# A change to a kernel

A Trainium2 kernel in Tile for eight cores. Each change is traced through the code before it is run; then its result is given, and at the end why.

## The inputs

From the reference program:

~~~python
D_MODEL = 1024
BATCH = 1
SEQ = 1024
DEPTH = 1
CHUNK = 64
QBLOCK = 128
MIX_WIDTH = D_MODEL
DIFF_HEADS = 4
DIFF_DH = 64
DIFF_VD = 2 * DIFF_DH
FOX_HEADS = 8
FOX_DH = 64
ROPE_THETA = 500000.0
ROPE_DIM = DIFF_DH // 4
D_FF = ((8 * D_MODEL // 3 + 255) // 256) * 256
EPS = 1e-5
NEG = -1e30
DIFF_QK_W = DIFF_HEADS * 2 * DIFF_DH
DIFF_V_W = DIFF_HEADS * DIFF_VD
FOX_W = FOX_HEADS * FOX_DH
PROJ_W = 2 * DIFF_QK_W + DIFF_V_W + 3 * FOX_W + FOX_HEADS
SPLITS = (DIFF_QK_W,
          2 * DIFF_QK_W,
          2 * DIFF_QK_W + DIFF_V_W,
          2 * DIFF_QK_W + DIFF_V_W + FOX_W,
          2 * DIFF_QK_W + DIFF_V_W + 2 * FOX_W,
          2 * DIFF_QK_W + DIFF_V_W + 3 * FOX_W)
MIX_WIDTH_2 = D_MODEL
CONV_A_WIDTH = D_MODEL // 4
CONV_A_K = 3
CONV_B_WIDTH = D_MODEL // 4
CONV_B_K = 31
SB_HEAD_DIM = 64
SB_HEADS = (MIX_WIDTH_2 - CONV_A_WIDTH - CONV_B_WIDTH) // SB_HEAD_DIM
SB_WIDTH = SB_HEADS * SB_HEAD_DIM
SB_BLOCK = 128
D_FF_2 = 4 * D_MODEL
def setup_float32(seed=0):
    out = dict(first_inputs(seed))
    for name, value in second_inputs(seed + 1).items():
        if name != "x":
            out[name + "_2"] = value
    return out
def setup_float32(seed=0):
    import zlib
    import numpy as np
    out = dict(_drawn_inputs(seed))
    spreads = {}
    factors = {'lam_q2': 2.773,
     'subln_g': 3.939,
     'norm2_g': 3.525,
     'g_attn_2': 3.025,
     'b_conv_b_2': 22.937,
     'ln_b_g_2': 64.0,
     'ln_b_b_2': 64.0,
     'g_ffn_2': 11.287,
     'g_final_2': 8.032}
    for name, (base, spread) in spreads.items():
        noise = np.random.default_rng([zlib.crc32(name.encode()), seed]).standard_normal(out[name].shape)
        drawn = base * np.exp(spread * noise) if base else spread * noise
        out[name] = __import__('jax').numpy.asarray(drawn.astype(out[name].dtype))
    for name, factor in factors.items():
        out[name] = (out[name] * factor).astype(out[name].dtype)
    return out
def setup_inputs():
    return {k: jnp.asarray(v).astype(jnp.bfloat16) for k, v in setup_float32(0).items()}
~~~

## The kernel

This version passes the check below. Parts that the changes do not touch are left out, as marked.

~~~python
import contextlib
import struct
import ml_dtypes
import numpy as np
import concourse.bass as bass
from concourse import mybir
AX = ("core_a", "core_b", "hbm")
A = mybir.AluOpType
F = mybir.ActivationFunctionType
BF = mybir.dt.bfloat16
F32 = mybir.dt.float32
HF = mybir.dt.float16
GROUPS = [list(range(8))]
NEG = -1e30
WARM0, WARM1, WARM2, WARM3, WARM4, WARM5 = 4, 12, 6, 6, 1, 1
def input_shard_spec():
    return {
        "x": (None, AX, None),
        "w_gate": (None, None, AX),
        "w_up": (None, None, AX),
        "w_down": (None, AX, None),
        "w_ff1_2": (None, None, AX),
        "w_ff2_2": (None, AX, None),
    }
# ... lines 25 to 47 left out
def _const_later():
    s2, s = np.arange(8)[:, None], np.arange(1024)[None, :]
    return np.where(s2 > s // 128, -1.0, 0.0).astype(np.float16)
# ... lines 51 to 67 left out
def kernel(tc, ins, outs):
    with contextlib.ExitStack() as st:
        st.enter_context(tc.manual_schedule())
        _kernel(tc, ins, outs, st)
def _kernel(tc, ins, outs, st):
# ... lines 73 to 84 left out
    def ps(shape=(128, 512), dt=F32):
        return pp.tile(list(shape), dt, name="ps", tag="ps")
    def fill(ap, word):
        return ap.bitcast(F32), struct.unpack("<f", struct.pack("<I", word))[0]
    hT1 = pool.tile([128, 8, 8, 128], HF, name="hT1")
    h2T = pool.tile([128, 2, 8, 8, 64], HF, name="h2T")
    rD = pool.tile([128, 8, 128], HF, name="rD")
    rF = pool.tile([128, 8, 64], HF, name="rF")
    rC = pool.tile([128, 8, 64], HF, name="rC")
    rO = pool.tile([128, 8, 64], HF, name="rO")
    rA = pool.tile([128, 2, 8, 64], F32, name="rA")
    h4T = h2T[:].rearrange("p a r c t -> p a (r c t)").bitcast(BF).rearrange("p a (r c t) -> p a r c t", r=8, c=8)
    x2T = hT1[:].rearrange("p r c t -> p (r c t)").bitcast(BF).rearrange("p (a r c t) -> p a r c t", a=2, r=8, c=8)
    rs = [pool.tile([128, 8, 512], BF, name="rs%d" % h) for h in range(2)]
    xs = s1.tile([128, 1024], BF, name="xs")
    for k, eng in enumerate((nc.sync, nc.scalar)):
        eng.dma_start(out=xs[:, 512 * k : 512 * k + 512], in_=ins["x"][0, :, 512 * k : 512 * k + 512])
    cb = pool.tile([128, 10 * 128 + 96], BF, name="cb")
# ... lines 103 to 109 left out
    eps1 = pool.tile([128, 4], F32, name="eps1")
# ... lines 111 to 114 left out
    warm = pool.tile([128, 1], F32, name="warm")
    nc.scalar.activation(warm[:], e5, F.Sqrt)
    prm = pool.tile([56, 128], BF, name="prm")
    def load_g(k):
        n = ("norm1_g", "norm2_g", "normf_g", "g_attn_2", "g_ffn_2", "g_final_2")[k]
        src = ins[n][:] if len(ins[n].shape) == 1 else ins[n][0]
        nc.sync.dma_start(out=prm[8 * k : 8 * k + 8, :], in_=src.rearrange("(c p) -> c p", p=128))
    rope = s1.tile([128, 2, 2, 512], HF, name="rope")
# ... lines 123 to 128 left out
    wqk = pool.tile([128, 8, 256], BF, name="wqk", tag="wqk")
    wv = pool.tile([128, 8, 193], BF, name="wv", tag="wv")
# ... lines 131 to 142 left out
    )
    def xchg(dst, src, sem, **kw):
        inc = cc.remote_dma_broadcast_einops(dst, src, remote_sem=cc.sems[sem], **kw)
        cc.wait_inc(cc.sems[sem], inc, acquire=[dst])
    QdT = s1.tile([128, 8, 2, 64], HF, name="QdT")
    KdT = s1.tile([128, 8, 2, 64], HF, name="KdT")
    QfT = s1.tile([128, 8, 2, 64], HF, name="QfT")
    KfT = s1.tile([128, 8, 2, 64], HF, name="KfT")
    V = s1.tile([128, 8, 194], HF, name="V")
    wcr = s1.tile([35, 32], BF, name="wcr")
# ... lines 153 to 159 left out
    pre = s1.tile([128, 8], F32, name="pre")
    nc.gpsimd.memset(pre[:, 0:1], 0.0)
    c3 = s1.tile([128, 8, 3], HF, name="c3")
    nc.gpsimd.memset(c3[:, :, 2], 1.0)
    def bc(c, n, k=8):
        return c.unsqueeze(2).to_broadcast([128, k, n])
    def warmup(n):
        if n:
            w = ps()
            for _ in range(n):
                nc.tensor.matmul(w[:], lhsT=ident, rhs=cb[:, 0:512], start=True, stop=True)
    identh = pool.tile([128, 128], HF, name="identh")
    gcol1 = pool.tile([128, 8], F32, name="gcol1")
    g1 = gcol1[:]
    sq0 = s1.tile([128, 1024], BF, name="sq0")
    ss0 = pool.tile([128, 2], F32, name="ss0")
# ... lines 176 to 180 left out
    r0 = pool.tile([128, 1], F32, name="r0")
# ... lines 182 to 185 left out
    hx = s1.tile([128, 1024], HF, name="hx")
# ... lines 187 to 193 left out
    for h in range(2):
        hs = wk.tile([128, 8, 64], HF, name="hs", tag="hs")
# ... lines 196 to 200 left out
    cf = pool.tile([128, 256], F32, name="cf")
    tri, onesf = cf[:, 0:128], cf[:, 128:256]
    rows = s1.tile([1, 128 + 768 + 256 + 8], BF, name="rows")
# ... lines 204 to 213 left out
    brow = pool.tile([1, 32], BF, name="brow")
# ... lines 215 to 219 left out
    xT = pool.tile([128, 8, 128], F32, name="xT", tag="xT")
# ... lines 221 to 225 left out
    def project(h):
# ... lines 227 to 229 left out
        ra = s1.tile([128, 512], HF, name="ra", tag="ra", bufs=2)
        rb = s1.tile([128, 512], HF, name="rb", tag="rb", bufs=2)
# ... lines 232 to 243 left out
    fgc = s1.tile([128, 8], F32, name="fgc")
    def vproj(j, lo, n):
        pv = ps((128, 4, 128))
        for i in range(4):
            for c in range(8):
                nc.tensor.matmul(
                    pv[:, i, 0:n], lhsT=hT1[:, 4 * j + i, c, :], rhs=wv[:, c, lo : lo + n], start=c == 0, stop=c == 7
                )
        r = slice(4 * j, 4 * j + 4)
        nc.vector.tensor_copy(fgc[:, r], pv[:, :, 64])
        nc.scalar.copy(V[:, r, 129:193], pv[:, :, 0:64])
    pvd = [None]
    def vdiff(b):
        if b % 4 == 0:
            pvd[0] = ps((128, 4, 128))
        pv = pvd[0]
        for c in range(8):
            nc.tensor.matmul(
                pv[:, b % 4, :], lhsT=hT1[:, b, c, :], rhs=wv[:, c, 0:128], start=c == 0, stop=c == 7
            )
        if b % 4 == 3:
            nc.scalar.copy(V[:, b - 3 : b + 1, 0:128], pv[:])
    class Att:
        def __init__(self, n, QT, KT, rows, mask, maskt, vlo, vn, osend):
            self.rows, self.mask, self.maskt, self.vlo, self.vn, self.osend = rows, mask, maskt, vlo, vn, osend
            self.Q, self.K = (t[:].rearrange("p r a t -> p (r a t)") for t in (QT, KT))
            self.mx = s1.tile([128, 8, 2], F32, name="mx" + n)
            self.nm = s1.tile([128, 8, 4], BF, name="nm" + n)
            self.PT = [s1.tile([128, 4 * g + 4, 512], HF, name="PT%d%s" % (g, n), tag="PT%d" % g) for g in range(2)]
# ... lines 273 to 285 left out
        def rowmax(self, g):
            r = slice(4 * g, 4 * g + 4)
            nc.vector.tensor_tensor(out=self.nm[:, r, 3], in0=self.mx[:, r, 0], in1=self.mx[:, r, g], op=A.min)
        def maxrow(self, g):
            pm = ps()
            w = self.rows
            for k in range(4):
                nc.tensor.matmul(
                    pm[0:w, k * 128 : k * 128 + 128], lhsT=self.nm[:, 4 * g + k, 4 - w : 4], rhs=ident, start=True, stop=True
                )
            nc.scalar.copy(self.Q[64 : 64 + w, g * 512 : g * 512 + 512], pm[0:w, :])
        def probs(self, g, kts):
            for kt in kts:
                t0, t1 = max(kt * 128, g * 512), g * 512 + 512
                diag = kt >= 4 * g
                p = ps()
                nc.tensor.matmul(
                    p[:, 0 : t1 - t0], lhsT=self.K[:, kt * 128 : kt * 128 + 128], rhs=self.Q[:, t0:t1], start=True, stop=not diag
                )
                if diag:
                    nc.tensor.matmul(p[:, 0:128], lhsT=ident, rhs=self.maskt, start=False, stop=True)
                nc.scalar.activation(self.PT[g][:, kt, t0 - g * 512 : 512], p[:, 0 : t1 - t0], F.Exp)
        def values(self, qt, on_act):
# ... lines 309 to 315 left out
            rd = s1.tile([128, 1], F32, name="rd", tag="rd", bufs=4)
            nc.vector.reciprocal(rd[:], o[:, vn : vn + 1])
            if on_act:
                nc.scalar.activation(self.osend[:, qt, :], o[:, 0:vn], F.Copy, scale=rd[:])
            else:
                nc.vector.tensor_scalar(out=self.osend[:, qt, :], in0=o[:, 0:vn], scalar1=rd[:], scalar2=None, op0=A.mult)
            return rd
    oD = s1.tile([128, 8, 128], HF, name="oD")
    oF = s1.tile([128, 8, 64], HF, name="oF")
# ... lines 325 to 328 left out
    onesr = pool.tile([1, 128], BF, name="onesr")
    nc.gpsimd.memset(onesr[:], 1.0)
    gcol = pool.tile([128, 48], F32, name="gcol")
    g2, gf, ga2, gff, gfin = (gcol[:, 8 * k : 8 * k + 8] for k in range(1, 6))
    gfa = pool.tile([128, 8], F32, name="gfa")
    lams = pool.tile([1, 4], F32, name="lams")
    lamb = pool.tile([128, 2], F32, name="lamb")
    neglam, negbf = lamb[:, 0:1], lamb[:, 1:2]
    project(0)
    lamt = s1.tile([1, 128], F32, name="lamt")
    nc.vector.tensor_copy(lams[:, 3:4], rows[:, 1152:1153])
    nc.vector.tensor_tensor(out=lamt[:], in0=rows[:, 896:1024], in1=rows[:, 1024:1152], op=A.mult)
    nc.vector.tensor_reduce(
        out=lams[:, 0:2], in_=lamt[:].rearrange("o (a b) -> o a b", a=2), op=A.add, axis=mybir.AxisListType.X
    )
    project(1)
# ... lines 345 to 348 left out
    wo = pool.tile([128, 8, 1024], BF, name="wo", tag="wo")
    wg = pool.tile([128, 8, 512], BF, name="wg", tag="wff1")
    wu = pool.tile([128, 8, 352], BF, name="wu")
    wd = pool.tile([128, 3, 1024], BF, name="wd")
# ... lines 353 to 361 left out
    sp = s1.tile([128, 8], F32, name="sp")
# ... lines 363 to 366 left out
    nc.vector.tensor_tensor_scan(
        out=pre[:, 1:8], data0=onesf[:, 0:7], data1=sp[:, 0:7], initial=0.0, op0=A.mult, op1=A.add
    )
    ad.scores(3)
# ... lines 371 to 381 left out
    for g in range(2):
        pk = ps()
        for k in range(4):
            nc.tensor.matmul(pk[0:3, k * 128 : k * 128 + 128], lhsT=c3[:, 4 * g + k, :], rhs=ident, start=True, stop=True)
        nc.scalar.copy(af.K[64:67, g * 512 : g * 512 + 512], pk[0:3, :])
    vdiff(2)
    ad.scores(6)
# ... lines 389 to 391 left out
    nc.vector.tensor_tensor(out=lams[:, 2:3], in0=lams[:, 1:2], in1=lams[:, 0:1], op=A.subtract)
    nc.vector.tensor_scalar(out=lams[:, 2:3], in0=lams[:, 2:3], scalar1=-0.2, scalar2=None, op0=A.add)
    vdiff(3)
    af.scores(0)
# ... lines 396 to 429 left out
    subg = pool.tile([128, 128], F32, name="subg")
# ... lines 431 to 438 left out
    od = pool.tile([128, 4, 128], F32, name="od")
    nc.vector.scalar_tensor_tensor(
        out=od[:], in0=rDv[:, :, 1, :], scalar=neglam, in1=rDv[:, :, 0, :], op0=A.mult, op1=A.add
    )
    sqd = pool.tile([128, 4, 128], F32, name="sqd")
    nc.vector.tensor_tensor(out=sqd[:], in0=od[:], in1=od[:], op=A.mult)
    ssd = pool.tile([128, 4], F32, name="ssd")
    nc.vector.tensor_reduce(out=ssd[:], in_=sqd[:], op=A.add, axis=mybir.AxisListType.X)
    nc.vector.tensor_scalar(out=ssd[:], in0=ssd[:], scalar1=1.0 / 128, scalar2=1e-5, op0=A.mult, op1=A.add)
    nc.gpsimd.tensor_tensor(out=ssd[:], in0=ssd[:], in1=mhalf.to_broadcast([128, 4]), op=A.pow)
    mix = pool.tile([128, 4, 128], HF, name="mix")
# ... lines 450 to 454 left out
    for h in range(4):
        nc.vector.scalar_tensor_tensor(
            out=mix[:, h, :], in0=od[:, h, :], scalar=ssd[:, h : h + 1], in1=subg[:], op0=A.mult, op1=A.mult
        )
    warmup(WARM0 + 2)
    wi2 = ins["w_in_2"][0].rearrange("(c p) n -> p c n", p=128)
    w2b = pool.tile([128, 8, 256], BF, name="w2b", tag="wqk")
    w2qk, w2c = w2b[:, :, 0:128], w2b[:, :, 128:256]
    w2v = pool.tile([128, 8, 193], BF, name="w2v", tag="wv")
# ... lines 464 to 471 left out
    def out_proj(w, first, second, between, after, ptag):
        mT = pool.tile([128, 8, 128], HF, name=ptag, tag=ptag)
        base, b2 = 0, 4
        pos = [[ps((128, 4, 64)) for q in range(2)] for h in range(2)]
        def part(h, b):
            for q in range(2):
                for m in range(4):
                    for k in range(b, b + 4):
                        nc.tensor.matmul(
                            pos[h][q][:, m, :], lhsT=w[:, k, (4 * q + m) * 128 : (4 * q + m) * 128 + 128],
                            rhs=mT[:, k, h * 64 : h * 64 + 64], start=k == base and m == 0, stop=k == b2 + 3 and m == 3,
                        )
                if b == b2:
                    after(h, q, pos[h][q])
        def turn(aps, b):
            pt = ps((128, 4, 128), HF)
            for k, ap in enumerate(aps):
                nc.tensor.transpose(pt[:, k, :], ap, identh)
            nc.vector.tensor_copy(mT[:, b : b + 4], pt[:])
        turn(first, base)
        warmup(2)
        part(0, base)
        if between is None:
            part(1, base)
            turn(second, b2)
        else:
            turn(second, b2)
            between(0)
            part(1, base)
        part(0, b2)
        if between is not None:
            between(1)
        part(1, b2)
    def squares(v, tag="sqh"):
        sq = wk.tile([128, 8, 64], BF, name="sqh", tag=tag)
        nc.scalar.activation(sq[:], v, F.Square)
        return sq
    def colsum(sq, w=None):
        pn = ps()
        for c in range(8):
            nc.tensor.matmul(pn[:, 0:64], lhsT=ones_d if w is None else w[:, c, :], rhs=sq[:, c, :], start=c == 0, stop=c == 7)
        return pn
    def rstd_of(src, eps=None):
        r = wk.tile([128, 64], F32, name="rstd", tag="rstd", bufs=4)
        if eps is None:
            nc.scalar.activation(r[:], src, F.Sqrt)
        else:
            nc.scalar.activation(r[:], src, F.Sqrt, bias=eps)
        nc.vector.reciprocal(r[:], r[:])
        return r
    def scaled(v, g):
        xg = wk.tile([128, 8, 64], F32, name="xg", tag="xg")
        nc.vector.tensor_tensor(out=xg[:], in0=v, in1=bc(g, 64), op=A.mult)
        return xg
    def times(xg, r, dst):
        nc.vector.tensor_tensor(out=dst, in0=xg[:], in1=r[:].unsqueeze(1).to_broadcast([128, 8, 64]), op=A.mult)
    def halves(x):
        return [x[:, :, h * 64 : h * 64 + 64] for h in range(2)]
    x1T = pool.tile([128, 8, 128], F32, name="x1T", tag="x1T")
    part1 = []
    def finish1(h, q, po):
        cr = slice(4 * q, 4 * q + 4)
        xs_, rs_ = x1T[:, cr, h * 64 : h * 64 + 64], xT[:, cr, h * 64 : h * 64 + 64]
        if q == 0:
            part1.append((
                wk.tile([128, 8, 64], BF, name="xb", tag="hs"), wk.tile([128, 8, 64], BF, name="sqh", tag="sqh")
            ))
        xb, sq = part1[h]
        nc.vector.tensor_tensor(out=xb[:, cr], in0=po[:], in1=rs_, op=A.add)
        nc.scalar.activation(sq[:, cr], xb[:, cr], F.Square)
        if h == 0:
            gather_half(xb, 0, q, 4 if q == 0 else 29)
        elif q == 1:
            xchg(rA[:, 0], rstd_of(colsum(part1[0][1])[:, 0:64], e5)[:], 25, repeat="R p f -> S p R f")
            gather_half(xb, 1, None, 5)
        nc.vector.tensor_tensor(out=xs_, in0=po[:], in1=rs_, op=A.add)
    def gather_half(xb, h, q, sem):
        cr = slice(0, 8) if q is None else slice(4 * q, 4 * q + 4)
        xchg(
            h4T[:, h, :, cr, :].rearrange("p r c t -> p r (c t)"), xb[:, cr].rearrange("p c t -> p (c t)"), sem,
            repeat="R p f -> S p R f",
        )
    def rstd1():
        xchg(rA[:, 1], rstd_of(colsum(part1[1][1])[:, 0:64], e5)[:], 26, repeat="R p f -> S p R f")
    bcr = pool.tile([128, 544], F32, name="bcr")
    wcr4 = pool.tile([35, 4, 32], BF, name="wcr4")
    wct = pool.tile([128, 35], F32, name="wct")
    def between1(step):
# ... lines 560 to 567 left out
        nc.tensor.matmul(pb[:], lhsT=onesr[:], rhs=rows[:, 384:896], start=True, stop=True)
        nc.scalar.copy(bcr[:, 0:512], pb[:])
        pb = ps()
        nc.tensor.matmul(pb[:, 0:32], lhsT=onesr[:], rhs=brow[:], start=True, stop=True)
        nc.scalar.copy(bcr[:, 512:544], pb[:, 0:32])
        pw = ps((128, 1024), BF)
        nc.tensor.transpose(pw[:, 0:35], wcr4[:].rearrange("p a b -> p (a b)"), ident[0:35, 0:35])
# ... lines 575 to 582 left out
    s1c.close()
    warmup(3)
    lngb = pool.tile([128, 512], F32, name="lngb")
    gf2 = pool.tile([128, 8], F32, name="gf2")
    gw = pool.tile([128, 8, 128], HF, name="gw")
    wcf = pool.tile([128, 9], F32, name="wcf")
    wB = pool.tile([128, 8, 32], BF, name="wB")
    wA = pool.tile([96, 32], BF, name="wA")
# ... lines 591 to 607 left out
    def pieces(h):
        return ((0, 6), (6, 8)) if h else ((0, 4), (4, 8))
    def down(fp, w, act, ks, h, sem, hooks):
        snd = [
            fp.tile([128, 8, b - a, 64], BF, name="snd%d_%d" % (h, q), tag="snd%d_%d" % (h, q), bufs=1)
            for q, (a, b) in enumerate(pieces(h))
        ]
        pds = {}
        nk = len(ks)
        early = 9 // (nk - 1) + 1
        def part(m, klo, khi):
            if m not in pds:
                pds[m] = ps()
            for k in range(klo, khi):
                kn = ks[k]
                nc.tensor.matmul(
                    pds[m][:], lhsT=w[0:kn, k, m * 128 : m * 128 + 128], rhs=act[0:kn, k, :], start=k == 0, stop=k == nk - 1
                )
        for m in range(early):
            part(m, 0, nk - 1)
        for m in range(8):
            part(m, nk - 1 if m < early else 0, nk)
            q = 0 if m < pieces(h)[0][1] else 1
            a, b = pieces(h)[q]
            dst, src = snd[q][:, :, m - a, :], pds[m][:].rearrange("p (r t) -> p r t", r=8)
            if m % 2 or h:
                nc.scalar.copy(dst, src)
            else:
                nc.vector.tensor_copy(dst, src)
            if m == b - 1:
                xchg(
                    rs[h][:, :, 64 * a : 64 * b], snd[q][:].rearrange("p s m t -> p s (m t)"), sem + q,
                    rearrange="R p S f -> S p R f",
                )
            if m in hooks:
                hooks[m]()
    def reduce_pe(h, resT, dst, then):
        xb = wk.tile([128, 8, 64], BF, name="xb", tag="hs")
        for a, b in pieces(h):
            pr = ps((128, b - a, 64))
            for r in range(8):
                nc.tensor.matmul(pr[:], lhsT=ident, rhs=rs[h][:, r, 64 * a : 64 * b], start=r == 0, stop=r == 7)
            res = resT[:, a:b, h * 64 : h * 64 + 64]
            nc.vector.tensor_tensor(out=xb[:, a:b], in0=pr[:], in1=res, op=A.add)
            then(xb, a, b)
            nc.vector.tensor_tensor(out=dst[:, a:b], in0=pr[:], in1=res, op=A.add)
    class ReduceSteps:
        def __init__(self, h, resT, dst, r2=None, split=512):
            self.h, self.resT, self.dst, self.r2, self.split = h, resT, dst, r2, split
            self.tmp = None
        def steps(self, lo, hi):
            d = self.dst.rearrange("p m t -> p (m t)")
            n = self.split
            for eng, a, b in ((nc.vector, 0, n), (nc.gpsimd, n, 512)):
                if a == b:
                    continue
                for r in range(lo, hi):
                    if r < 7:
                        first = rs[self.h][:, 0, a:b] if r == 0 else d[:, a:b]
                        eng.tensor_tensor(out=d[:, a:b], in0=first, in1=rs[self.h][:, r + 1, a:b], op=A.add)
            if hi == 8:
                if self.r2 is not None:
                    nc.vector.tensor_tensor(
                        out=self.dst, in0=self.dst, in1=self.r2[:].unsqueeze(1).to_broadcast([128, 8, 64]), op=A.mult
                    )
                nc.vector.tensor_tensor(
                    out=self.dst, in0=self.dst, in1=self.resT[:, :, self.h * 64 : self.h * 64 + 64], op=A.add
                )
    x2n = pool.tile([128, 8, 128], F32, name="x2n")
    x2h = [wk.tile([128, 8, 64], F32, name="x2h%d" % h, tag="x2h") for h in range(2)]
    mid = [{}, {}]
    def mid_a(h, xb, a=0, b=8):
        if a == 0:
            mid[h]["sq"] = wk.tile([128, 8, 64], BF, name="sqh", tag="sqh")
        nc.scalar.activation(mid[h]["sq"][:, a:b], xb[:, a:b], F.Square)
        xchg(
            x2T[:, h, :, a:b, :].rearrange("p r c t -> p r (c t)"), xb[:, a:b].rearrange("p c t -> p (c t)"),
            31 if h and b == 8 else 10 + h, repeat="R p f -> S p R f",
        )
    def mid_0():
        xb = wk.tile([128, 8, 64], BF, name="xb", tag="hs")
        nc.vector.tensor_copy(xb[:], x2h[0][:])
        mid_a(0, xb)
    def mid_b(h):
        sq = mid[h]["sq"]
        mid[h]["p1"], mid[h]["p2"] = colsum(sq), colsum(sq, gw)
    def mid_c(h):
        p1, p2 = mid[h]["p1"], mid[h]["p2"]
        u = wk.tile([128, 64], F32, name="u", tag="u")
        nc.vector.tensor_scalar(out=u[:], in0=p1[:, 0:64], scalar1=1e-6, scalar2=1e-11, op0=A.mult, op1=A.add)
        nc.vector.tensor_tensor(out=u[:], in0=u[:], in1=p2[:, 0:64], op=A.add)
        xchg(rA[:, h], rstd_of(u[:])[:], 27 + h, repeat="R p f -> S p R f")
        r1 = wk.tile([128, 64], F32, name="rstd", tag="rstd", bufs=4)
        nc.scalar.activation(r1[:], p1[:, 0:64], F.Sqrt, bias=e5)
        nc.vector.reciprocal(r1[:], r1[:])
        mid[h]["r1"] = r1
    def mid_d(h):
        r1 = mid[h]["r1"]
        xg = wk.tile([128, 8, 64], F32, name="xg", tag="xg")
        nc.gpsimd.tensor_tensor(out=xg[:], in0=x2h[h][:], in1=bc(gf, 64), op=A.mult)
        nc.gpsimd.tensor_tensor(
            out=x2n[:, :, h * 64 : h * 64 + 64], in0=xg[:], in1=r1[:].unsqueeze(1).to_broadcast([128, 8, 64]), op=A.mult
        )
    gfa8 = pool.tile([128, 8], F32, name="gfa8")
    def scale_w2():
        for c in range(8):
            nc.gpsimd.tensor_scalar(
                out=w2qk[:, c, 0:64], in0=w2qk[:, c, 0:64], scalar1=gfa8[:, c : c + 1], scalar2=None, op0=A.mult
            )
            nc.gpsimd.tensor_scalar(
                out=w2b[:, c, 64:256], in0=w2b[:, c, 64:256], scalar1=gfa[:, c : c + 1], scalar2=None, op0=A.mult
            )
            nc.gpsimd.tensor_scalar(
                out=w2v[:, c, 0:96], in0=w2v[:, c, 0:96], scalar1=gfa[:, c : c + 1], scalar2=None, op0=A.mult
            )
    def scale_wf1():
        for c in range(8):
            nc.vector.tensor_scalar(
                out=wf1[:, c, :], in0=wf1[:, c, :], scalar1=gff[:, c : c + 1], scalar2=None, op0=A.mult
            )
    fpc = contextlib.ExitStack()
    fp = fpc.enter_context(tc.sbuf_pool(name="fp", bufs=2, reuse_waits="tile"))
    red0 = ReduceSteps(0, x1T, x2h[0][:], None, 320)
    for h in range(2):
        act = fp.tile([128, 4, 512], BF, name="act", tag="act")
        for m, mm in enumerate((128, 128, 96)):
            pg, pu = ps(), ps()
            halved = h == 0 and m == 0
            for lo, hi in ((0, 4), (4, 8)) if halved else ((0, 8),):
                for po, w in ((pg, wg), (pu, wu)):
                    for c in range(lo, hi):
                        nc.tensor.matmul(
                            po[0:mm], lhsT=w[:, c, m * 128 : m * 128 + mm], rhs=h4T[:, h, :, c, :], start=c == 0, stop=c == 7
                        )
            if halved:
                rstd1()
            sg = fp.tile([128, 512], F32, name="sg", tag="sg")
            um = fp.tile([128, 512], F32, name="um", tag="um", bufs=1)
            rr = rA[0:mm, h].rearrange("p r t -> p (r t)")
            nc.vector.tensor_tensor(out=sg[0:mm], in0=pg[0:mm], in1=rr, op=A.mult)
            nc.scalar.activation(sg[0:mm], sg[0:mm], F.Silu)
            nc.vector.tensor_tensor(out=um[0:mm], in0=pu[0:mm], in1=rr, op=A.mult)
            nc.vector.tensor_tensor(out=act[0:mm, m, :], in0=sg[0:mm], in1=um[0:mm], op=A.mult)
            if h == 0 and m == 0:
                later_parameters()
                nc.vector.tensor_scalar(out=gfa8[:], in0=gfa[:], scalar1=0.125, scalar2=None, op0=A.mult)
                scale_w2()
            if h == 0 and m == 1:
                wo2 = pool.tile([128, 8, 1024], BF, name="wo2", tag="wo")
                wf2 = pool.tile([128, 4, 1024], BF, name="wf2")
                for t in (wo2, wf2):
                    nc.vector.memset(t[0:1, 0, 0:1], 0.0)
                nc.sync.dma_start(out=wo2[:], in_=ins["w_out_2"][0].rearrange("(c p) n -> p c n", p=128))
                nc.sync.dma_start(out=wf2[:], in_=ins["w_ff2_2"][0].rearrange("(c p) n -> p c n", p=128))
            if h == 1 and m:
                red0.steps(4 * m - 4, 4 * m)
            if h == 1 and m == 2:
                wf1 = pool.tile([128, 8, 512], BF, name="wf1", tag="wff1")
                nc.sync.dma_start(out=wf1[:], in_=ins["w_ff1_2"][0].rearrange("(c p) n -> p c n", p=128))
        if h == 0:
            down(fp, wd, act, (128, 128, 96), h, 6, {})
        else:
            down(
                fp, wd, act, (128, 128, 96), h, 8,
                {1: mid_0, 3: scale_wf1, 5: lambda: mid_b(0), 7: lambda: mid_c(0)},
            )
# ... lines 774 to 776 left out
    Q2T = s3.tile([128, 8, 2, 64], HF, name="Q2T")
    K2T = s3.tile([128, 8, 2, 64], HF, name="K2T")
    us = s3.tile([96, 1026], HF, name="us")
    bs = s3.tile([128, 1056], HF, name="bs")
    u0 = s3.tile([32, 8, 2, 64], HF, name="u0")
    ga0 = s3.tile([32, 8, 2, 64], HF, name="ga0")
    th = s3.tile([32, 8, 2, 64], F32, name="th")
    r2A = s3.tile([32, 8, 64], F32, name="r2A")
    vT = s3.tile([96, 8, 2, 64], HF, name="vT")
# ... lines 786 to 788 left out
    def rows2(ap):
        return ap.rearrange("p (r t) -> p r t", r=8)
    def proj_qk(h):
        pq = ps()
        for c in range(8):
            nc.tensor.matmul(pq[:], lhsT=w2qk[:, c, :], rhs=x2T[:, h, :, c, :], start=c == 0, stop=c == 7)
        for t, b0 in ((Q2T, 0), (K2T, 64)):
            nc.vector.tensor_tensor(out=t[0:64, :, h, :], in0=rows2(pq[b0 : b0 + 64]), in1=rA[b0 : b0 + 64, h], op=A.mult)
    def proj(ref, w, n, h, lo, hi):
        if lo == 0:
            ref[h] = ps()
        for c in range(lo, hi):
            nc.tensor.matmul(
                ref[h][0:n], lhsT=w[:, c, 0:n], rhs=x2T[:, h, :, c, :], start=c == 0, stop=c == 7
            )
    def proj_c(h, lo, hi):
        proj(pcs, w2c, 128, h, lo, hi)
    def proj_v(h, lo, hi):
        proj(pvs, w2v, 96, h, lo, hi)
        if hi == 8:
            nc.vector.tensor_tensor(out=vT[:, :, h, :], in0=rows2(pvs[h][0:96]), in1=rA[0:96, h], op=A.mult)
    def gate(h):
        nc.vector.tensor_tensor(out=th[:, :, h, :], in0=rows2(pcs[h][96:128]), in1=rA[96:128, h], op=A.mult)
        nc.scalar.activation(th[:, :, h, :], th[:, :, h, :], F.Tanh, scale=0.5)
    def gated(h):
        g = ga0[:, :, h, :]
        nc.vector.tensor_tensor(out=g, in0=rows2(pcs[h][64:96]), in1=rA[64:96, h], op=A.mult)
        nc.vector.scalar_tensor_tensor(out=g, in0=th[:, :, h, :], scalar=1.0, in1=g, op0=A.add, op1=A.mult)
    def square_r(h):
        nc.gpsimd.tensor_tensor(out=r2A[:], in0=rA[0:32, h], in1=rA[0:32, h], op=A.mult)
    def evac_c(h):
        pcx = pcs[h]
        ac = s3.tile([32, 512], F32, name="ac", tag="ac")
        nc.vector.tensor_tensor(out=rows2(ac[:]), in0=rows2(pcx[0:32]), in1=r2A[:], op=A.mult)
        nc.vector.tensor_tensor(out=u0[:, :, h, :], in0=rows2(pcx[32:64]), in1=rows2(ac[:]), op=A.mult)
    proj_c(0, 0, 4)
    reduce_pe(1, x1T, x2h[1][:], lambda xb, a, b: mid_a(1, xb, a, b))
    for t in (Q2T, K2T):
        nc.gpsimd.memset(*fill(t[64:128].rearrange("p r a t -> p (r a t)"), 0))
# ... lines 828 to 845 left out
    V2 = s3.tile([128, 8, 96], HF, name="V2")
    def turn_v():
        pv = ps((128, 8, 128), HF)
        vf = vT[:].rearrange("p r a t -> p (r a t)")
        for r in range(8):
            nc.tensor.transpose(pv[:, r, 0:96], vf[:, r * 128 : r * 128 + 128], identh[0:96, 0:96])
        nc.vector.tensor_copy(V2[:], pv[:, :, 0:96])
    Q2f = Q2T[:].rearrange("p r a t -> p (r a t)")
    K2f = K2T[:].rearrange("p r a t -> p (r a t)")
    Lt = [s3.tile([128, 4 * g + 4, 512], HF, name="Lt%d" % g) for g in range(2)]
    aT = [s3.tile([128, 4 * g + 4, 512], HF, name="aT%d" % g) for g in range(2)]
    def zmat(p, g, sb, stop):
        t0, t1 = max(sb * 128, g * 512), g * 512 + 512
        diag = sb >= 4 * g
        nc.tensor.matmul(
            p[:, 0 : t1 - t0], lhsT=K2f[:, sb * 128 : sb * 128 + 128], rhs=Q2f[:, t0:t1], start=True, stop=stop and not diag
        )
        if diag:
            nc.tensor.matmul(p[:, 0:128], lhsT=ident, rhs=mask_s, start=False, stop=stop)
        return t0, t1
    def softplus(g, sbs):
        for sb in sbs:
            p = ps()
            t0, t1 = zmat(p, g, sb, True)
            nc.scalar.activation(Lt[g][:, sb, t0 - g * 512 : 512], p[:, 0 : t1 - t0], F.Softplus)
    def suffixes(g):
        pz = ps()
        for sb in range(4 * g + 4):
            t0 = max(sb * 128, g * 512) - g * 512
            nc.tensor.matmul(
                pz[0:8, t0:512], lhsT=hot[:, sb, :], rhs=Lt[g][:, sb, t0:512], start=sb == 0, stop=sb == 4 * g + 3
            )
        hi, lo = (Q2f[b0 : b0 + 8, g * 512 : g * 512 + 512] for b0 in (64, 96))
        nc.vector.tensor_scalar(out=hi, in0=pz[0:8, :], scalar1=60000.0, scalar2=None, op0=A.min)
        nc.vector.scalar_tensor_tensor(out=lo, in0=pz[0:8, :], scalar=60000.0, in1=hi, op0=A.min, op1=A.subtract)
    def weights(g, sbs):
        for sb in sbs:
            p = ps()
            t0, t1 = zmat(p, g, sb, False)
            nc.tensor.matmul(p[:, 0 : t1 - t0], lhsT=neg_u, rhs=Lt[g][:, sb, t0 - g * 512 : 512], start=False, stop=True)
            nc.scalar.activation(aT[g][:, sb, t0 - g * 512 : 512], p[:, 0 : t1 - t0], F.Exp)
    cs = s3.tile([128, 8, 64], HF, name="cs")
    def conv_b(j):
        for i in range(4):
            t0 = (4 * j + i) * 128
            for k in range(8):
                nc.tensor.matmul(
                    pcvs[j][:, i, 32:64], lhsT=bs[:, t0 + 4 * k : t0 + 4 * k + 128], rhs=wB[:, k, :],
                    start=k == 0, stop=k == 7,
                )
    oS = s3.tile([128, 8, 64], HF, name="oS")
    def values2(j):
        po = ps((128, 2, 256))
        for i in range(2):
            tb = 2 * j + i
            for sb in range(tb + 1):
                nc.tensor.matmul(
                    po[:, i, 0:64], lhsT=aT[tb // 4][:, sb, (tb % 4) * 128 : (tb % 4) * 128 + 128], rhs=V2[:, sb, 0:64],
                    start=sb == 0, stop=sb == tb,
                )
        (nc.scalar.copy if j > 1 else nc.vector.tensor_copy)(oS[:, 2 * j : 2 * j + 2, :], po[:, :, 0:64])
    u0f = u0[:].rearrange("p r a t -> p (r a t)")
    ga0f = ga0[:].rearrange("p r a t -> p (r a t)")
# ... lines 909 to 918 left out
    for i in range(4):
        (nc.gpsimd if i % 2 else nc.vector).tensor_copy(bs[32 * i : 32 * i + 32, 30 - i : 1054 - i], ga0f)
    evac_c(1)
    suffixes(0)
    softplus(1, range(4, 8))
    for k in range(3):
        (nc.vector if k == 2 else nc.gpsimd).tensor_copy(us[32 * k : 32 * k + 32, 2 - k : 1026 - k], u0f)
    turn_v()
    pcvs = [ps((128, 4, 128)) for j in range(2)]
# ... lines 928 to 930 left out
    for j in range(2):
# ... lines 932 to 934 left out
        nc.vector.tensor_tensor(
            out=cs[:, 4 * j : 4 * j + 4, 32:64], in0=pcvs[j][:, :, 32:64],
            in1=bcr[:, 512:544].unsqueeze(1).to_broadcast([128, 4, 32]), op=A.add,
        )
        nc.vector.tensor_tensor(
# ... lines 940 to 945 left out
    gb = pool.tile([128, 256], F32, name="gb")
    gbv = gb[:].rearrange("p (r c) -> p r c", r=8)
    bst = pool.tile([128, 6], F32, name="bst")
    nc.vector.bn_stats(out=bst[:], in_=rC[:, :, 32:64])
    mv = pool.tile([128, 2], F32, name="mv")
    nc.vector.bn_aggr(out=mv[:], in_=bst[:])
    rl = pool.tile([128, 1], F32, name="rl")
    nc.vector.tensor_scalar(out=rl[:], in0=mv[:, 1:2], scalar1=1e-5, scalar2=None, op0=A.add)
    nc.gpsimd.tensor_tensor(out=rl[:], in0=rl[:], in1=mhalf, op=A.pow)
    nc.vector.tensor_scalar(
        out=gbv, in0=rC[:, :, 32:64], scalar1=mv[:, 0:1], scalar2=rl[:], op0=A.subtract, op1=A.mult
    )
    nc.vector.tensor_tensor(out=gb[:], in0=gb[:], in1=lngb[:, 0:256], op=A.mult)
    nc.vector.tensor_tensor(out=gb[:], in0=gb[:], in1=lngb[:, 256:512], op=A.add)
    tb_ = pool.tile([128, 256], F32, name="tb_")
    mix2 = pool.tile([128, 512], HF, name="mix2")
    nc.gpsimd.tensor_copy(mix2[:, 0:256].rearrange("p (r c) -> p r c", r=8), rC[:, :, 0:32])
    nc.scalar.activation(tb_[:], gb[:], F.Tanh)
    for j in range(4):
        values2(j)
    nc.vector.scalar_tensor_tensor(out=mix2[:, 256:512], in0=tb_[:], scalar=1.0, in1=gb[:], op0=A.add, op1=A.mult)
    xchg(rO[:], oS[:], 13, rearrange="R p S f -> S p R f")
    s3c.close()
    late = st.enter_context(tc.sbuf_pool(name="late", bufs=1, reuse_waits="tile"))
    warmup(WARM5)
    x3p = late.tile([128, 2, 8, 64], F32, name="x3p")
    part3, sq3 = [], []
    ms2 = late.tile([128, 2, 64], F32, name="ms2")
    dg = late.tile([128, 8, 128], BF, name="dg")
    x3T = pool.tile([128, 8, 128], F32, name="x3T", tag="xT")
    def finish2(h, q, po):
        cr = slice(4 * q, 4 * q + 4)
        xs_, rs_ = x3T[:, cr, h * 64 : h * 64 + 64], x2n[:, cr, h * 64 : h * 64 + 64]
        if q == 0:
            part3.append(wk.tile([128, 8, 64], BF, name="xb", tag="hs"))
            sq3.append(wk.tile([128, 8, 64], BF, name="sqh", tag="sqh"))
        xb = part3[h]
        nc.vector.tensor_tensor(out=xb[:, cr], in0=po[:], in1=rs_, op=A.add)
        if h == 0:
            gather_half(xb, 0, q, 14 if q == 0 else 30)
        elif q == 1:
            gather_half(xb, 1, None, 15)
        nc.vector.tensor_tensor(out=xs_, in0=po[:], in1=rs_, op=A.add)
        nc.scalar.activation(sq3[h][:, cr], xs_, F.Square)
        if h and q:
            nc.scalar.activation(warm[:], e5, F.Sqrt)
    def means2():
        xs_ = halves(x3T)
        sums = [colsum(sq) for sq in sq3]
        for h in range(2):
            ms = late.tile([128, 64], F32, name="ms_%d" % h)
            nc.vector.tensor_scalar(out=ms[:], in0=sums[h][:, 0:64], scalar1=1e-6, scalar2=None, op0=A.add)
            nc.vector.scalar_tensor_tensor(out=ms2[:, h, :], in0=ms[:], scalar=1e-6, in1=ms[:], op0=A.mult, op1=A.mult)
            nc.gpsimd.tensor_tensor(
                out=x3p[:, h], in0=xs_[h], in1=ms[:].unsqueeze(1).to_broadcast([128, 8, 64]), op=A.mult
            )
        for c in range(8):
            nc.vector.tensor_scalar(out=dg[:, c, :], in0=ident, scalar1=gfin[:, c : c + 1], scalar2=None, op0=A.mult)
# ... lines 1004 to 1007 left out
    )
    warmup(WARM2)
    outv = out[0].rearrange("(r t) d -> t r d", t=128)
    class Unit:
        def __init__(self, h, t0, n, y_all, sem, parts):
            self.h, self.t0, self.n, self.y_all, self.sem, self.parts = h, t0, n, y_all, sem, parts
            self.w = late.tile([128, 8, n], BF, name="w%d" % sem)
            self.sq = late.tile([128, 8, n], BF, name="sq%d" % sem)
            self.py = None
        def x3(self, a, b):
            return x3p[:, self.h, a:b, self.t0 : self.t0 + self.n]
        def squares(self, a, b):
            nc.scalar.activation(self.sq[:, a:b], self.w[:, a:b], F.Square)
        def reduce(self, a, b, base):
            self.pr = ps((128, b - a, self.n))
            for r in range(8):
                nc.tensor.matmul(
                    self.pr[:], lhsT=ident, rhs=rs[1][:, r, base + a * self.n : base + b * self.n], start=r == 0, stop=r == 7
                )
            nc.vector.tensor_tensor(out=self.w[:, a:b], in0=self.pr[:], in1=self.x3(a, b), op=A.add)
            self.squares(a, b)
        def transpose(self, a, b):
            if a == 0:
                self.py = [ps() for k in range(2)]
            for c in range(a, b):
                nc.tensor.matmul(
                    self.py[c // 4][0 : self.n, (c % 4) * 128 : (c % 4) * 128 + 128], lhsT=self.w[:, c, :], rhs=dg[:, c, :],
                    start=True, stop=True,
                )
        def norm(self):
            n = self.n
            pn = ps()
            nc.tensor.matmul(
                pn[0:n, 0:1], lhsT=ms2[0:1, self.h, self.t0 : self.t0 + n], rhs=onesf[0:1, 0:1], start=True, stop=False
            )
            for c in range(8):
                nc.tensor.matmul(pn[0:n, 0:1], lhsT=self.sq[:, c, :], rhs=ones_d[:, 0:1], start=False, stop=c == 7)
            self.r = late.tile([n, 1], F32, name="r%d" % self.sem)
            nc.scalar.activation(self.r[:], pn[0:n, 0:1], F.Sqrt)
            nc.vector.reciprocal(self.r[:], self.r[:])
        def gather(self):
            n = self.n
            y = late.tile([n, 1024], BF, name="y%d" % self.sem)
            nc.vector.tensor_scalar(out=y[:, 0:512], in0=self.py[0][0:n, :], scalar1=self.r[:], scalar2=None, op0=A.mult)
            nc.scalar.activation(y[:, 512:1024], self.py[1][0:n, :], F.Copy, scale=self.r[:])
            for q in range(self.parts):
                c = slice(q * 1024 // self.parts, (q + 1) * 1024 // self.parts)
                xchg(self.y_all[:, :, c], y[:, c], self.sem + q, repeat="R p f -> S p R f")
        def store(self):
            t = self.t0 + 64 * self.h
            for q in range(self.parts):
                c = slice(q * 1024 // self.parts, (q + 1) * 1024 // self.parts)
                nc.sync.dma_start(out=outv[t : t + self.n, :, c], in_=self.y_all[:, :, c])
    units = [
        Unit(0, 0, 64, hT1[0:64].rearrange("p a b c -> p (a b c)").bitcast(BF).rearrange("p (r d) -> p r d", r=8), 18, 1),
        Unit(1, 0, 32, h2T[0:32].rearrange("p a b c d -> p (a b c d)").bitcast(BF).rearrange("p (r d) -> p r d", r=8), 19, 1),
        Unit(1, 32, 32, h2T[32:64].rearrange("p a b c d -> p (a b c d)").bitcast(BF).rearrange("p (r d) -> p r d", r=8), 20, 2),
    ]
    fpc = contextlib.ExitStack()
    fp = fpc.enter_context(tc.sbuf_pool(name="fp2", bufs=2, reuse_waits="tile"))
    acc0 = x1T[:].rearrange("p c t -> p (c t)")[:, 0:512]
    def reduce0(eng, a, b):
        w0, x0 = (v.rearrange("p m t -> p (m t)") for v in (units[0].w[:], x3p[:, 0]))
        for r in range(8):
            first = x0[:, a:b] if r == 0 else acc0[:, a:b]
            dst = w0 if r == 7 else acc0
            eng.tensor_tensor(out=dst[:, a:b], in0=first, in1=rs[0][:, r, a:b], op=A.add)
    for h in range(2):
        act = fp.tile([128, 4, 512], BF, name="act", tag="act")
        pgs = {}
        def gate2(m, lo, hi):
            if lo == 0:
                pgs[m] = ps()
            for c in range(lo, hi):
                nc.tensor.matmul(
                    pgs[m][:], lhsT=wf1[:, c, m * 128 : m * 128 + 128], rhs=h4T[:, h, :, c, :], start=c == 0, stop=c == 7
                )
        if h == 0:
            for lo, hi in ((0, 4), (4, 8)):
                for m in range(2):
                    gate2(m, lo, hi)
        for m in range(4):
            if m not in pgs:
                gate2(m, 0, 8)
            pg = pgs[m]
            if h == 0 and m == 0:
                means2()
            rl_ = fp.tile([128, 512], F32, name="rl_", tag="sg")
            nc.scalar.activation(rl_[:], pg[:], F.Relu)
            if h == 1 and m < 3:
                nc.scalar.activation(act[:, m, :], rl_[:], F.Square)
            else:
                nc.vector.tensor_tensor(out=act[:, m, :], in0=rl_[:], in1=rl_[:], op=A.mult)
            if h == 1 and m == 0:
                reduce0(nc.vector, 0, 256)
                reduce0(nc.gpsimd, 384, 512)
                reduce0(nc.vector, 256, 384)
        if h == 0:
            down(fp, wf2, act, (128,) * 4, h, 16, {})
    units[0].squares(0, 8)
    def down_quarter(u, spans, sem, hooks):
        av = act[:].rearrange("p k (r a t) -> p k a r t", r=8, a=2)
        base = 256 * u
        pds = {}
        def part(m, klo, khi):
            if m not in pds:
                pds[m] = ps((128, 1 if m >= 6 else 2, 8, 32))
            for i in range(pds[m].shape[1]):
                for k in range(klo, khi):
                    nc.tensor.matmul(
                        pds[m][:, i], lhsT=wf2[:, k, (m + i) * 128 : (m + i) * 128 + 128], rhs=av[:, k, u],
                        start=k == 0 and i == 0, stop=k == 3 and i == pds[m].shape[1] - 1,
                    )
        early = 3 if u == 0 else 0
        if early:
            part(0, 0, early)
            part(2, 0, early)
        for q, (lo, hi) in enumerate(spans):
            snd = fp.tile([128, 8, hi - lo, 32], BF, name="sq%d_%d" % (u, q), tag="sq%d_%d" % (u, q), bufs=1)
            for m in [m for m in (0, 2, 4, 6, 7) if lo <= m < hi]:
                part(m, early if m < 4 else 0, 4)
                n = pds[m].shape[1]
                dst, srcp = snd[:, :, m - lo : m - lo + n, :], pds[m][:].rearrange("p i r t -> p r i t")
                (nc.vector.tensor_copy if m in (2, 6) else nc.scalar.copy)(dst, srcp)
                if m in hooks:
                    hooks[m]()
            xchg(
                rs[1][:, :, base + 32 * lo : base + 32 * hi], snd[:].rearrange("p s m t -> p s (m t)"), sem + q,
                rearrange="R p S f -> S p R f",
            )
    def close0():
        units[0].transpose(0, 8)
        units[0].norm()
        units[0].gather()
    down_quarter(0, ((0, 8),), 22, {0: close0})
    down_quarter(1, ((0, 6), (6, 8)), 23, {})
    nc.gpsimd.tensor_copy(units[0].y_all[0:1, 0, 0:1], units[0].y_all[0:1, 0, 0:1])
    units[0].store()
    fpc.close()
    warmup(WARM4)
    a, b = units[1:]
    a.reduce(0, 8, 0)
    b.reduce(0, 6, 256)
    a.transpose(0, 8)
    a.norm()
    b.reduce(6, 8, 256)
    a.gather()
    b.transpose(0, 8)
    b.norm()
    b.gather()
    a.store()
    b.store()
~~~

## The check

Each version is built for the chip and then run in the instruction-level simulator with its race detector on. The run must end, and the outputs must be finite and agree with the reference within bounds. A version can fail by a data race, a semaphore race, a deadlock, NaN or inf, wrong values, a read of memory that it has not written, or a refusal by the build. The simulator fills memory that was never written with NaN and refuses most reads of bytes that still belong to an earlier tile. Tile gives a tile its slot at its first write; tiles of one tag take their slots in the order in which the code first writes them, while other ready work may be reordered; a deadlock over slots is found when the kernel is built.

## Change 1, to the kernel above

~~~diff
--- before.py
+++ after.py
@@ -1065,6 +1065,10 @@
     ]
     fpc = contextlib.ExitStack()
     fp = fpc.enter_context(tc.sbuf_pool(name="fp2", bufs=2, reuse_waits="tile"))
+    def close0():
+        units[0].transpose(0, 8)
+        units[0].norm()
+        units[0].gather()
     acc0 = x1T[:].rearrange("p c t -> p (c t)")[:, 0:512]
     def reduce0(eng, a, b):
         w0, x0 = (v.rearrange("p m t -> p (m t)") for v in (units[0].w[:], x3p[:, 0]))
@@ -1072,41 +1076,57 @@
             first = x0[:, a:b] if r == 0 else acc0[:, a:b]
             dst = w0 if r == 7 else acc0
             eng.tensor_tensor(out=dst[:, a:b], in0=first, in1=rs[0][:, r, a:b], op=A.add)
-    for h in range(2):
-        act = fp.tile([128, 4, 512], BF, name="act", tag="act")
-        pgs = {}
-        def gate2(m, lo, hi):
-            if lo == 0:
-                pgs[m] = ps()
-            for c in range(lo, hi):
-                nc.tensor.matmul(
-                    pgs[m][:], lhsT=wf1[:, c, m * 128 : m * 128 + 128], rhs=h4T[:, h, :, c, :], start=c == 0, stop=c == 7
-                )
-        if h == 0:
-            for lo, hi in ((0, 4), (4, 8)):
-                for m in range(2):
-                    gate2(m, lo, hi)
-        for m in range(4):
-            if m not in pgs:
-                gate2(m, 0, 8)
-            pg = pgs[m]
-            if h == 0 and m == 0:
-                means2()
-            rl_ = fp.tile([128, 512], F32, name="rl_", tag="sg")
-            nc.scalar.activation(rl_[:], pg[:], F.Relu)
-            if h == 1 and m < 3:
-                nc.scalar.activation(act[:, m, :], rl_[:], F.Square)
-            else:
-                nc.vector.tensor_tensor(out=act[:, m, :], in0=rl_[:], in1=rl_[:], op=A.mult)
-            if h == 1 and m == 0:
-                reduce0(nc.vector, 0, 256)
-                reduce0(nc.gpsimd, 384, 512)
-                reduce0(nc.vector, 256, 384)
-        if h == 0:
-            down(fp, wf2, act, (128,) * 4, h, 16, {})
-    units[0].squares(0, 8)
+    def squares_dve(u):
+        nc.vector.tensor_tensor(out=u.sq[:], in0=u.w[:], in1=u.w[:], op=A.mult)
+    act = fp.tile([128, 4, 512], BF, name="act", tag="act")
+    pgs = {}
+    def gate2(m, lo, hi):
+        if lo == 0:
+            pgs[m] = ps()
+        for c in range(lo, hi):
+            nc.tensor.matmul(
+                pgs[m][:], lhsT=wf1[:, c, m * 128 : m * 128 + 128], rhs=h4T[:, 0, :, c, :], start=c == 0, stop=c == 7
+            )
+    for lo, hi in ((0, 4), (4, 8)):
+        for m in range(2):
+            gate2(m, lo, hi)
+    for m in range(4):
+        if m not in pgs:
+            gate2(m, 0, 8)
+        if m == 0:
+            means2()
+        rl_ = fp.tile([128, 512], F32, name="rl_", tag="sg")
+        nc.scalar.activation(rl_[:], pgs[m][:], F.Relu)
+        nc.vector.tensor_tensor(out=act[:, m, :], in0=rl_[:], in1=rl_[:], op=A.mult)
+    down(fp, wf2, act, (128,) * 4, 0, 16, {})
+    act = fp.tile([128, 4, 512], BF, name="act", tag="act")
+    def gate_unit(u, m):
+        pg = ps((128, 8, 32))
+        for c in range(8):
+            nc.tensor.matmul(
+                pg[:], lhsT=wf1[:, c, m * 128 : m * 128 + 128], rhs=h4T[:, 1, :, c, 32 * u : 32 * u + 32],
+                start=c == 0, stop=c == 7,
+            )
+        rl_ = fp.tile([128, 512], F32, name="rl_", tag="sg")
+        rv, av = rl_[:, 0:256], act[:, m, 256 * u : 256 * u + 256]
+        nc.scalar.activation(rv, pg[:].rearrange("p r t -> p (r t)"), F.Relu)
+        if u == 1 and m == 3:
+            nc.vector.tensor_tensor(out=av, in0=rv, in1=rv, op=A.mult)
+        else:
+            nc.scalar.activation(av, rv, F.Square)
+    def store0():
+        nc.sync.dma_start(out=outv[0:64, :, :], in_=units[0].y_all[:, :, :])
+    acc1 = x1T[:].rearrange("p c t -> p (c t)")[:, 512:768].rearrange("p (m t) -> p m t", t=32)
+    def reduce1(eng, a, b):
+        u = units[1]
+        for r in range(8):
+            first = u.x3(a, b) if r == 0 else acc1[:, a:b]
+            dst = u.w[:, a:b] if r == 7 else acc1[:, a:b]
+            eng.tensor_tensor(
+                out=dst, in0=first, in1=rs[1][:, r, 32 * a : 32 * b].rearrange("p (m t) -> p m t", t=32), op=A.add
+            )
     def down_quarter(u, spans, sem, hooks):
-        av = act[:].rearrange("p k (r a t) -> p k a r t", r=8, a=2)
+        av = act[:].rearrange("p k (a r t) -> p k a r t", r=8, a=2)
         base = 256 * u
         pds = {}
         def part(m, klo, khi):
@@ -1118,42 +1138,50 @@
                         pds[m][:, i], lhsT=wf2[:, k, (m + i) * 128 : (m + i) * 128 + 128], rhs=av[:, k, u],
                         start=k == 0 and i == 0, stop=k == 3 and i == pds[m].shape[1] - 1,
                     )
-        early = 3 if u == 0 else 0
-        if early:
-            part(0, 0, early)
-            part(2, 0, early)
+        early = 3
+        part(0, 0, early)
+        part(2, 0, early)
         for q, (lo, hi) in enumerate(spans):
             snd = fp.tile([128, 8, hi - lo, 32], BF, name="sq%d_%d" % (u, q), tag="sq%d_%d" % (u, q), bufs=1)
             for m in [m for m in (0, 2, 4, 6, 7) if lo <= m < hi]:
                 part(m, early if m < 4 else 0, 4)
                 n = pds[m].shape[1]
                 dst, srcp = snd[:, :, m - lo : m - lo + n, :], pds[m][:].rearrange("p i r t -> p r i t")
-                (nc.vector.tensor_copy if m in (2, 6) else nc.scalar.copy)(dst, srcp)
+                (nc.vector.tensor_copy if u == 0 and m in (2, 6) else nc.scalar.copy)(dst, srcp)
                 if m in hooks:
                     hooks[m]()
             xchg(
                 rs[1][:, :, base + 32 * lo : base + 32 * hi], snd[:].rearrange("p s m t -> p s (m t)"), sem + q,
                 rearrange="R p S f -> S p R f",
             )
-    def close0():
-        units[0].transpose(0, 8)
-        units[0].norm()
-        units[0].gather()
-    down_quarter(0, ((0, 8),), 22, {0: close0})
+    gate_unit(0, 0)
+    reduce0(nc.vector, 0, 256)
+    reduce0(nc.gpsimd, 384, 512)
+    reduce0(nc.vector, 256, 384)
+    squares_dve(units[0])
+    for m in range(1, 4):
+        gate_unit(0, m)
+    gate_unit(1, 0)
+    down_quarter(0, ((0, 8),), 22, {2: close0})
+    store0()
+    for m in range(1, 4):
+        gate_unit(1, m)
+    a, b = units[1:]
+    reduce1(nc.gpsimd, 6, 8)
+    reduce1(nc.vector, 0, 6)
+    squares_dve(a)
     down_quarter(1, ((0, 6), (6, 8)), 23, {})
-    nc.gpsimd.tensor_copy(units[0].y_all[0:1, 0, 0:1], units[0].y_all[0:1, 0, 0:1])
-    units[0].store()
     fpc.close()
-    warmup(WARM4)
-    a, b = units[1:]
-    a.reduce(0, 8, 0)
-    b.reduce(0, 6, 256)
     a.transpose(0, 8)
     a.norm()
+    a.gather()
+    warmup(WARM4)
+    b.reduce(0, 6, 256)
+    b.transpose(0, 6)
     b.reduce(6, 8, 256)
-    a.gather()
-    b.transpose(0, 8)
+    b.transpose(6, 8)
     b.norm()
     b.gather()
+    nc.gpsimd.tensor_copy(a.y_all[0:1, 0, 0:1], a.y_all[0:1, 0, 0:1])
     a.store()
     b.store()
~~~

### Trace

1. The diff, in order.
 - `close0` moves up, and its body is unchanged (PSUM `py`, `pn`; semaphore 18).
 - The `for h` loop is split. Half 0 keeps `act`, `gate2`, `means2` and `down(...,0,16)`.
 - Half 1 becomes `gate_unit(u, m)`: one bank `ps((128, 8, 32))`, `rl_` under tag `sg`, and `act` columns `256*u`.
 - `squares_dve` replaces the ScalarE squares for units 0 and 1.
 - `store0` issues the first output store on sync earlier, without the Pool touch.
 - `acc1` and `reduce1` sum `rs[1][:, r, 0:256]` into `units[1].w` on Pool and DVE.
 - `down_quarter`: `av` gets order `(a r t)`, `early` is 3 for both units, and unit 1 evacuates on ScalarE.
 - The order of calls changes: `gate_unit(1, 1..3)` now follow `down_quarter(0)`.
 - Tail: `a.gather()` comes before `b.reduce`, `b.transpose` is split, and the touch moves to `a.y_all`.

2. `gate_unit` shapes. The rhs `h4T[:, 1, :, c, 32*u : 32*u+32]` is [128, 8, 32], 256 columns, and the output is 256 fp32, 1 KiB of one bank. `av` is 256 wide and ordered (r t). The new view `(a r t)` with r=8, a=2 gives t=32, so `av[:, k, u]` starts at 256u with r stride 32. Trip u=0, m=0 writes columns 0:256; u=1, m=3 writes 256:512 of k=3. Each `act` element that `down_quarter(u)` reads is written by `gate_unit(u, 0..3)` earlier in the code. The layouts agree.

3. `early = 3` with u=1. `part(0,0,3)` starts with k=0, i=0 as `first_mm`. For i=1, k=0 the bits are clear, so it overwrites, as the PSUM page of the Trainium skill states. The stop falls at k=3, i=1. `pds[0]` and `pds[2]` are separate tiles. The chains are whole.

4. Does the hook at m=2 starve PSUM slots? At m=2 both `pds[0]` and `pds[2]` have been copied out, and `pds[4]` is not yet allocated. `close0` takes two `py` and one `pn`, each with readers that follow in the same hook. Nothing waits on a later first write.

5. `reduce1`. `acc1` is x1T columns 512:768, and `acc0` is 0:512: no overlap. `[p, m, t]` with t=32 gives 8 blocks. `reduce1(nc.gpsimd, 6, 8)` reads `rs[1][:, r, 192:256]`; the vector call reads 0:192. Their base is that of the removed `a.reduce(0, 8, 0)`. At r=0 `first` is `u.x3(a, b)`, written by `means2`; at r=1..6 `acc1` is updated; at r=7 the result goes to `u.w`. All operands are in SBUF, so memory space is no bar to Pool. `squares_dve(a)` reads both halves of `w`, and Tile records Pool's write against it. `norm` reads `sq` afterwards. The sum is fp32 up to the last rounding, so the values stand.

6. `acc1` against earlier users of x1T: `reduce_pe(1, x1T, ...)` and `red0` read it in the first layer, before `x2n` and everything that leads to `rs[1]` arriving. These are accesses on the same core and are tracked.

7. `store0`. It reads `units[0].y_all`, filled through `xchg(..., 18)` with `acquire=[dst]`. `a.store()` and `b.store()` in the passing version also relied on that acquire, with no touch. Every core issues its own unit 0 gather before its `store0`, so a sync queue held there does not hold back the gathers it needs. No cycle appears.

8. Tail. `b.transpose(0, 6)` allocates both `py`, and `b.transpose(6, 8)` writes `py[1]` columns 256:512. Each matmul is its own `start`/`stop` on disjoint columns, and cleared bits leave data alone. `b.reduce(6, 8, 256)` writes `w[:, 6:8]` before those matmuls. This closes.

9. Remote writes: who still reads the destination? Unit 1's `y_all` is `h2T[0:32]`, all 8192 elements per partition. `h4T` is a bitcast of the same `h2T`. Slot r=k covers elements 1024k to 1024k+1023, and half a=1 of h4T covers 4096 to 8191. Gathers from ranks 4 to 7 therefore land, on partitions 0:32, on exactly what `rhs=h4T[:, 1, :, c, ...]` reads.

10. What kept them apart before? A peer's `a.gather` needs `a.reduce`, which needs quarter 0 from every core (semaphore 22). A core sent quarter 0 only after its whole h=1 loop, since `act` for all four m came from full-width gates. Arrival of quarter 0 therefore proved that the core had finished reading h4T.

11. After the change: on core Y the order is `gate_unit(0, 0..3)`, `gate_unit(1, 0)`, `down_quarter(0)` with semaphore 22, then `gate_unit(1, 1..3)`. Quarter 0's data depends only on `act` columns 0:256. Quarter 0 from Y now says nothing about Y's last three gate groups, which still read `h4T[:, 1, :, c, 32:64]` on partitions 0:128.

12. Does another wait restore the order? On peer X, `a.gather()` needs `a.py` and `a.r`, hence `units[1].w`, `sq`, hence semaphore 22. X's `a.transpose` follows X's own `down_quarter(1)` matmuls on TensorE, but those use X's `act`, not anything from Y. Y's quarter 1 (semaphores 23, 24) does follow Y's gates, but its first consumer on X is `b.reduce(0, 6, 256)`, now written after `a.gather()`. Semaphore 18 comes from `close0`, before Y's `gate_unit(1, 1)`. None of these orders Y's reads before X's write.

13. Could `xchg` itself hold the sender until the receiver is free? The printed helper passes `dst`, `src`, `remote_sem`, then `wait_inc` on arrival. No ready signal is printed, and the setup of `cc` is left out. The receiving core's acquire orders later readers of `dst`; it does not show that a peer's write waits for Y's earlier reads.

14. Unit 2's destination `h2T[32:64]` is different: `b.gather` needs semaphores 23 and 24 from every core, and each core sends those after all its gates. That one closes. Unit 0's destination is `hT1[0:64]`, last read as `x2T` in the second layer's projections, well before `rs[0]` is exchanged. That also closes.

15. Weighing: shapes, accumulation, slots and operands all close. The open point is unit 1's gather from a peer, written into `h2T[0:32]` while the slower core may still stream `h4T[:, 1]` for `gate_unit(1, 1..3)`. In lockstep timing the gather comes late, so values could survive, but no printed wait orders the two accesses. The forecast is a data race on h2T, held back only by the possibility that the hidden exchange setup orders it.

Verdict before the run: it fails with a data race (chance of passing: 37 in 100).

### Result

The version failed with a data race.

~~~text
concourse.bass_interp.WorkerRaceCondition: Worker process crashed during simulation: 1 (exit code 1), 2 (exit code 1), 3 (exit code 1), 4 (exit code 1), 5 (exit code 1), 6 (exit code 1), 7 (exit code 1)
Worker 1 raised bass_rust.RaceCondition: Multi-core race on h2T_109: prior op issued by core 0, current op issued by core 7 (detected on core 0)
WRITE(h2T_109) without proper synchronization with prior op READ(h2T_109) which is core 0 PE instruction #2579, but this WRITE is only synchronized with core 0 PE instructions through #2545.
Prior Instruction I-2469 :  PE Matmult wait:S[DVE_88]>=295 out=[dt.float32@ps_2468_set:[[256, 128], [1, 256]]] in=[dt.bfloat16@h2T_109_set+4128:[[8192, 128], [512, 8], [1, 32]], dt.bfloat16@wf1_1411_set+384:[[4096, 128], [1, 128]]] start_tensor_calc=True stop_tensor_calc=False tile_size=(128, 128) tile_position=(0, 0) ldweights=False  layer=timed_kernel
Current Instruction I-2572 :  PL RemoteDMABroadcastHostgenTriggerAnt wait:S[Activation_88]>=164 out=[dt.bfloat16@h2T_109_set:[[8192, 32], [1, 8192]]] in=[dt.bfloat16@y19_2569_set:[[1024, 32], [1, 1024]]] contiguous_bytes=2048 remote_sem=120 remote_sem_name=collective_19_88 local_sem_update=SyncUpdate(sync_type='semaphore', id=147, ant_name='DMAHOSTGEN2_88', update_mode='sem-add-imm', update_value=16, update_reg=None) src_stride_d=0 src_stride_i=262144 src_stride_j=0 dst_stride_s=2048 dst_stride_i=262144 dst_stride_j=0 dim_i=32 dim_j=1 dst_shared=False cce=0 cce_dtype=0 replica_group_size=8 por [cut]
Prior Instruction Traceback:
File "kernel.py", line 71, in kernel
_kernel(tc, ins, outs, st)
File "kernel.py", line 1168, in _kernel
gate_unit(1, m)
File "kernel.py", line 1106, in gate_unit
nc.tensor.matmul(
~~~

## Trying a fix

Steps 9 to 12 found this fault. Core 7's write h2T_109 from y19 on collective_19 is `a.gather()`; core 0's read #2579, at offset 4128 = 4096 + 32 with wf1 offset 384 = 3 * 128, is c=0 of `gate_unit(1, 3)`, beyond #2545.

~~~diff
--- before.py
+++ after.py
@@ -1061,5 +1061,5 @@
     units = [
         Unit(0, 0, 64, hT1[0:64].rearrange("p a b c -> p (a b c)").bitcast(BF).rearrange("p (r d) -> p r d", r=8), 18, 1),
-        Unit(1, 0, 32, h2T[0:32].rearrange("p a b c d -> p (a b c d)").bitcast(BF).rearrange("p (r d) -> p r d", r=8), 19, 1),
+        Unit(1, 0, 32, hT1[64:96].rearrange("p a b c -> p (a b c)").bitcast(BF).rearrange("p (r d) -> p r d", r=8), 19, 1),
         Unit(1, 32, 32, h2T[32:64].rearrange("p a b c d -> p (a b c d)").bitcast(BF).rearrange("p (r d) -> p r d", r=8), 20, 2),
     ]
~~~

Unit 1 now lands in `hT1[64:96]`, last read as `x2T` by the second projections. Every core sends `rs[0]` and quarter 0 after those, and the gather needs quarter 0 from all. Unit 0 keeps `hT1[0:64]`; units 1 and 2 already shared h2T by partitions. No space is added. The risks are a left-out use of the upper partitions and a second race that the first one hid; both look small. Chance of passing: 86 in 100.

The patched version passed the check.

The run confirms that with unit 1's destination at `hT1[64:96]` the kernel passes, race detector included; the patched version was not run on a chip. The patch cures the fault, adds no wait and gives up nothing of the change. That `x2T` is last read by the second projections rests partly on left-out calls. Another place to mend is `a.gather()`, put back after `b.reduce(0, 6, 256)`, at the cost of sending it later (not run).

## Why change 1 failed

A peer's push needs proof that the receiver has finished its reads. `cc.wait_inc`, as called in the exchange helper, executes nothing and orders this core's later accesses to the buffers in `acquire=`. In the passing kernel the full-width gates came before `down_quarter(0)`, so quarter 0's arrival covered every read of `h4T`. The change puts `gate_unit(1, 1..3)` after `down_quarter(0)`, and it also puts `a.gather()` before `b.reduce(0, 6, 256)`, whose data every core sends after all its gates. The push is then left with quarter 0's arrival, which no longer covers those reads.

On a chip nothing shown orders the two accesses either: core 7 sends after its own `down_quarter(1)` matmuls, which say nothing of core 0's progress, though neither code nor message shows the write landing before core 0's read (not run).

The trace in hindsight. The forecast was right. Steps 9 to 12 decided it and hold. Step 13 rested on the left-out `cc` setup; the message settles its doubt, since it finds the write ordered with core 0's PE only through an instruction before the read. Step 14 relies partly on left-out projection calls for the last `x2T` reads. Its clearing of `h2T[32:64]` agrees with the patched version, which keeps that destination and passed.

To carry over. When a change sends a partial result before the rest of a buffer's reads, check whether a peer's later push into that buffer has that result's arrival as its only proof that the reads were done.
